# A change to a kernel

A Trainium2 kernel in raw Bass. Each change is traced through the code before it is run; then its result is given, and at the end why.

## The inputs

From the reference program:

~~~python
D_MODEL = 1024
BATCH = 1
SEQ = 512
DEPTH = 1
DEC_BATCH = 8
DEC_SEQ = 4
PAST_LEN = 4096
PAGE_SIZE = 128
GLA_HEADS = 4
GLA_DK = D_MODEL // 16
GLA_DV = D_MODEL // 8
GLA_QK = GLA_HEADS * GLA_DK
GLA_V = GLA_HEADS * GLA_DV
GLA_RANK = 16
GLA_TAU = 16.0
GLA_CHUNK = 64
M_HEADS = 4
M_DH = D_MODEL // 8
M_WIDTH = M_HEADS * M_DH
M_CHUNK = 64
CONV_W = 4
FORGET_BIAS = 3.0
R_WIDTH = D_MODEL // 2
R_BLOCKS = 8
R_BS = R_WIDTH // R_BLOCKS
R_C = 8.0
D_FF = 2816
FFN_CONV_W = 3
N_BRANCH = 3
EPS = 1e-6
IN_SIZES = (GLA_QK, GLA_QK, GLA_V, GLA_V, GLA_RANK,
            M_WIDTH, M_HEADS, M_HEADS, M_WIDTH,
            R_WIDTH, R_WIDTH,
            N_BRANCH * D_MODEL)
D_IN = sum(IN_SIZES)
D_BRANCH = GLA_V + M_WIDTH + R_WIDTH
kernel_name = 'hybrid_gla_mlstm_rglru_convffn_step'
~~~

The reference program's inputs, by name, type and shape:

~~~text
x_prompt: float32 [1, 512, 1024]
x_sample: float32 [8, 4, 1024]
state_gla_S: float32 [1, 8, 4, 64, 128]
state_mlstm_C: float32 [1, 8, 4, 128, 128]
state_mlstm_n: float32 [1, 8, 4, 128]
state_mlstm_m: float32 [1, 8, 4]
state_mlstm_conv: float32 [1, 8, 3, 512]
state_rglru_h: float32 [1, 8, 512]
state_rglru_conv: float32 [1, 8, 3, 512]
state_ffn_conv: float32 [1, 8, 2, 5632]
norm_mix_g: float32 [1, 1024]
w_in: float32 [1, 1024, 6680]
b_in: float32 [1, 6680]
w_gla_a2: float32 [1, 16, 256]
b_gla_a2: float32 [1, 256]
gla_norm_g: float32 [1, 512]
mlstm_conv_w: float32 [1, 4, 512]
mlstm_conv_b: float32 [1, 512]
w_mlstm_q: float32 [1, 4, 128, 128]
w_mlstm_k: float32 [1, 4, 128, 128]
w_mlstm_v: float32 [1, 4, 128, 128]
mlstm_norm_g: float32 [1, 512]
rglru_conv_w: float32 [1, 4, 512]
rglru_conv_b: float32 [1, 512]
w_rglru_r: float32 [1, 8, 64, 64]
b_rglru_r: float32 [1, 512]
w_rglru_i: float32 [1, 8, 64, 64]
b_rglru_i: float32 [1, 512]
rglru_lambda: float32 [1, 512]
w_branch: float32 [1, 1536, 1024]
w_out: float32 [1, 1024, 1024]
norm_ffn_g: float32 [1, 1024]
w_up: float32 [1, 1024, 5632]
ffn_conv_w: float32 [1, 3, 5632]
ffn_conv_b: float32 [1, 5632]
w_down: float32 [1, 2816, 1024]
norm_f_g: float32 [1024]
~~~

## The kernel

This version passes the check below. Parts that the changes do not touch are left out, as marked.

~~~python
from contextlib import ExitStack
import numpy as np
import concourse.bass as bass
from concourse import mybir
F32 = mybir.dt.float32
F32R = mybir.dt.float32r
ALU = mybir.AluOpType
ACT = mybir.ActivationFunctionType
X = mybir.AxisListType.X
P = 128
D_MODEL, SEQ, NB, LS = 1024, 512, 8, 4
TS = NB * LS
T = SEQ + TS
HT = T // 2
DK, DV, H = 64, 128, 4
RANK = 16
CHUNK = 64
NCH = SEQ // CHUNK
MCH = 128
NMC = SEQ // MCH
CW, FW = 4, 3
D_FF = 2816
NF = D_FF // P
KD = D_MODEL // P
# ... lines 25 to 33 left out
PW = CW - 1 + SEQ
SW = CW - 1 + LS
PADM = PW + NB * SW
CONVM = PADM - (CW - 1)
# ... lines 38 to 41 left out
U_SMALL, U_QKV, U_MU, U_RX, U_RY, U_GG, U_MO, U_GB = 0, 1, 9, 13, 17, 21, 25, 29
# ... lines 43 to 50 left out
P_G1, P_G2, P_GG, P_MG, P_MCW, P_MCB, P_RCW, P_RCB, P_BR, P_BI, P_LAM = 52, 60, 68, 72, 76, 92, 96, 112, 116, 120, 124
P_FW, P_FB, P_A2 = 128, 128 + 3 * 2 * NF, 128 + 4 * 2 * NF
PAR_N = P_A2 + 2
# ... lines 54 to 63 left out
def layer(nc, io):
    ctx = ExitStack()
    with ctx:
        sems = {}
        def s(name):
            if name not in sems:
                sems[name] = ctx.enter_context(nc.semaphore("s_" + name))
            return sems[name]
        BASE = 16512
        def at(name, shape, off, dt=F32):
            return nc.alloc_sbuf_tensor_at(name, shape, dt, offset=BASE + off)
# ... lines 75 to 78 left out
        RB = up32(553 * 4)
# ... lines 80 to 88 left out
        par = at("par", [P, PAR_N], o + 1024)
        cst = at("cst", [P, 8], o + 2272)
        o += 2304
        gv = at("gv", [P, H, T], o)
# ... lines 93 to 105 left out
        qk = at("qk", [P, 4, T], o)
        qz = at("qz", [P, 2, 2, T], o + 4 * TB)
# ... lines 108 to 113 stand in the diff
        gst = at("gst", [P, 2, P], o + 6 * TB + 2048)
        ogh = at("ogh", [P, H, T], o, F32R)
# ... lines 116 to 118 left out
        rx = at("rx", [P, 4, PADM], o)
        orh = at("orh", [P, 4, PADM], o, F32R)
        o += RXB
        ry = at("ry", [P, 4, T], o)
        orl = at("orl", [P, 4, T], o, F32R)
        ml = at("ml", [P, KD, T], o - RXB, F32R)
        o += 4 * TB
        pm = at("pm", [P, 4, PADM], o)
        xs2 = at("xs2", [TS, D_MODEL], o)
        o += RXB
        w0 = o
# ... lines 130 to 137 left out
        xp2 = at("xp2", [P, 4, D_MODEL], w0 + 8 * TB)
        rows = [at(f"row{i}", [4, 553], w0 + i * RB) for i in range(9)]
        rowf, lf, ra, rl0, ri0, rm, rF, rmm, rr = rows
        rowi = at("rowi", [4, T], w0 + 9 * RB)
        big = at("big", [P, T], w0 + 10 * RB)
# ... lines 143 to 149 stand in the diff
        junk = at("junk", [P, D_MODEL], m0_)
        gvt = at("gvt", [CHUNK, H, DV], m0_)
        ket = at("ket", [CHUNK, 2, P], m0_ + 2048)
        gat = at("gat", [CHUNK, H, CHUNK], m0_ + 3072)
        ot = at("ot", [CHUNK, H, DV], m0_ + 4096)
        on = at("on", [CHUNK, H, DV], m0_ + 6144)
# ... lines 156 to 165 left out
        bd = at("bd", [P, 2, 4, P], o + 11552)
        ch = at("ch", [P, NB, P], o + 11552)
        cols = at("cols", [P, 5, 100], o + 15648)
        ecol = at("ecol", [P, 5, 68], o + 17664)
        rowb = at("rowb", [4, T], o + 19040)
# ... lines 171 to 178 stand in the diff
        dcb = sml[:, 32:80]
        nt = sml[:, 80:112]
        c4 = sml[:, 112:116]
        mstat = sml[:, 116:126]
        h0t = sml[:, 128:160]
        gsum, grs = sml[:, 160:164], sml[:, 164:168]
        mden, mrec, msum, mrs = (sml[:, 168 + 4 * i:172 + 4 * i] for i in range(4))
        lz, lz2, lp = (sml[:, 184 + 4 * i:188 + 4 * i] for i in range(3))
# ... lines 187 to 205 left out
        fstat = at("fstat", [P, 10], f2 + 6016 + 2 * TB)
        assert BASE + f2 + 6016 + 2 * TB + 64 <= 229368
# ... lines 208 to 217 stand in the diff
        def halves(i):
            return pair(i).rearrange("p (a b) -> p a b", a=2)[:, :, 0:HT]
        def split(ap):
            return ap.rearrange("p (a b) -> p a b", a=2)
        def bank(i):
            return ps[:, i * 512:(i + 1) * 512]
        def sam(ap, width=SW):
            return ap.rearrange("p (b w) -> p b w", w=width)
# ... lines 226 to 230 left out
        def prompt_cols(k):
            return slice(CHUNK * k, CHUNK * (k + 1)) if k < NCH else slice(SEQ, T)
        def mcols(c):
            return slice(MCH * c, MCH * (c + 1)) if c < NMC else slice(SEQ, T)
        visits = {}
# ... lines 236 to 265 stand in the diff
        @block.sync
        def _(sp):
# ... lines 268 to 273 left out
            def load(slot, src, kt):
                sp.dma_start(stage[:, slot, 0:kt], src).then_inc(s(f"stage{slot}"), 16)
# ... lines 276 to 300 left out
            for n, name in enumerate(("w_rglru_r", "w_rglru_i")):
                for r in range(2):
                    src = io[name][0].rearrange("(t r) d e -> r d t e", r=2)[r]
# ... lines 304 to 306 left out
            for n in range(3):
                gates = tiles(w_in, C_GATE + GATE_OF[n] * D_MODEL, KD)
                rows_ = BRANCH_ROWS[n]
                outs = w_branch[rows_:rows_ + 512, :].rearrange("(k p) (m c) -> m p k c", p=P, c=P)
                u0 = U_GB + KD * n
                def pair_of_units(i):
                    for r in range(2):
                        slot = (u0 + r) % 2
# ... lines 315 to 351 left out
        def _(pool):
            done = [0]
            def then(ins):
                done[0] += 1
                ins.then_inc(s("pool_step"), 1)
                pool.wait_ge(s("pool_step"), done[0])
# ... lines 358 to 391 left out
        def _(pe):
            mm = nc.tensor.matmul
            def tr(out, in_, k):
                return nc.tensor.transpose(out, in_, ident[0:k, 0:k])
# ... lines 396 to 431 left out
            def v_a2(_):
# ... lines 433 to 440 left out
            def v_rows(_):
# ... lines 442 to 449 left out
            def v_gla(k):
# ... lines 451 to 458 left out
                if 1 <= k <= NCH + 1:
                    c = k - 1
                    n = CHUNK if c < NCH else TS
                    cs = prompt_cols(c)
# ... lines 463 to 479 left out
                if k <= NCH:
                    n = CHUNK if k < NCH else TS
                    cs = prompt_cols(k)
                    if k == 0:
                        pe.wait_ge(s("ke"), 1)
                        pe.wait_ge(s("evac"), U_MU)
                        pe.wait_ge(s("cols"), 1)
                        pe.wait_ge(s("ecol"), 1)
                    else:
                        pe.wait_ge(s("gvt"), k)
                        pe.wait_ge(s("gat"), k)
# ... lines 491 to 498 left out
                if 1 <= k <= NCH:
                    if k >= 2:
                        pe.wait_ge(s("t3_copied"), k - 1)
                    for j in range(2):
                        ins = mm(bank(7)[:, j * 256:(j + 1) * 256], ket[:, j, :], gvt[:, 2 * j:2 * j + 2, :],
                                 start=True, stop=True)
                    ins.then_inc(s("ds"), 1)
            def v_gd(h):
                pe.wait_ge(s("vb"), h + 1)
# ... lines 508 to 524 stand in the diff
                if i == 0:
                    pe.wait_ge(s("bd_in"), 64)
                    pe.wait_ge(s("ss_new"), H)
# ... lines 528 to 537 stand in the diff
                pe.wait_ge(s("or"), 4)
                pe.wait_ge(s("rg_copied"), 4)
                for i in range(4):
                    ins = tr(bank(4)[0:9, i * P:(i + 1) * P], rhn[:, i, :], P)
                ins.then_inc(s("state_tr"), 1)
            def v_mqk(_):
                pe.wait_ge(s("wq_in"), 48)
                pe.wait_ge(s("state_rows"), 3)
# ... lines 546 to 554 left out
            def v_mA(c):
                n = MCH if c < NMC else TS
                cs = mcols(c)
# ... lines 558 to 573 left out
            def v_mB(c):
# ... lines 575 to 609 left out
            def v_sI(h):
# ... lines 611 to 620 left out
                ins.then_inc(s("sI"), 1)
            def v_mout(_):
                pe.wait_ge(s("ch_new"), H)
                pe.wait_ge(s("m3_copied"), NMC + 1)
                for h in range(H):
                    tr(bank(4)[:, h * P:(h + 1) * P], ct[:, h, 0:P], P)
                tr(bank(5)[0:H, 0:P], ct[:, :, P], P)
# ... lines 628 to 634 stand in the diff
                for what, k in visits.get((u, part), []):
                    parts[what](k)
            def gb_unit(n, slot, hi, lo, u, between=None):
                pe.wait_ge(s("lo"), u + 1)
                pe.wait_ge(s("gate_ev"), n)
                gemm(halves(0), slot, 0, KT_IN, x_of(xh), x_of(xl)).then_inc(s("gate_mm"), 1)
# ... lines 641 to 643 left out
                gemm(halves(1), slot, KT_IN, 4, x_of(hi), x_of(lo)).then_inc(s("gemm"), 1)
            start()
            pe.wait_ge(s("xl"), KD)
            for u in range(U_GB):
                if u >= 2:
                    pe.wait_ge(s("evac"), u - 1)
                unit(u, u % 2, u % 2, xh, xl)
                visit(u, 0)
            pe.wait_ge(s("evac"), U_GB)
# ... lines 653 to 737 left out
        def _(act):
            func = nc.scalar.activation
            done = [0]
            def then(ins):
                done[0] += 1
                ins.then_inc(s("act_step"), 1)
                act.wait_ge(s("act_step"), done[0])
            eps, one = cst[:, 0:1], cst[:, 1:2]
            outs = [0]
            def store(dst, src, eng=None):
                outs[0] += 16
                (eng or act).dma_start(dst, src).then_inc(s("out"), 16)
            def hi(u):
                slot, kt = u % 2, kt_of(u)
# ... lines 752 to 759 left out
            def hi_at(k, u0, kt):
                slot = u0 % 2
# ... lines 762 to 801 left out
            def evac(u):
                src = halves(u % 2)
# ... lines 804 to 826 left out
                else:
                    i = u - U_MO
                    if i == 0:
                        act.wait_ge(s("og"), 1)
                        act.wait_ge(s("ss_new"), H)
                    ins = func(split(mo[:, i, :]), src, ACT.Sigmoid, bias=par[:, PB_MO + i:PB_MO + i + 1])
                ins.then_inc(s("evac"), 1)
            a2v = ps[:, 2048:4096].rearrange("p (j a b) -> p j a b", j=2, a=2)[:, :, :, 0:HT]
            def v_a2(_):
                act.wait_ge(s("a2"), 1)
# ... lines 837 to 849 stand in the diff
            def v_rows(_):
                act.wait_ge(s("cols"), 1)
                func(dcb, bank(5)[:, P:P + 48], ACT.Exp)
                func(ecol[:, 0:4, :], cols[:, 0:4, 32:100], ACT.Exp)
# ... lines 854 to 864 stand in the diff
                    func(dec[:, 16 * j:16 * j + NCH], bc[:, j, CHUNK - 1:SEQ:CHUNK], ACT.Exp, scale=1.0 / 16)
                    ins = func(dec[:, 16 * j + NCH:16 * j + 16], bc[:, j, SEQ + LS - 1:T:LS], ACT.Exp, scale=1.0 / 16)
                ins.then_inc(s("dec"), 1)
            def v_gla(k):
                if k >= 2:
# ... lines 870 to 872 left out
                    func(gv[:, :, prompt_cols(c)], bank(7)[:, 0:H * CHUNK].rearrange("p (h t) -> p h t", h=H)[:, :, 0:n],
                         ACT.Copy).then_inc(s("t3_copied"), 1)
                if 1 <= k <= NCH + 1:
                    c = k - 1
                    n = CHUNK if c < NCH else TS
                    act.wait_ge(s("t2"), c + 1)
                    if c:
                        act.wait_ge(s("on"), c)
                    func(ot[0:n], bank(6)[0:n].rearrange("p (h d) -> p h d", h=H), ACT.Copy).then_inc(s("ot"), 1)
                if k <= NCH:
# ... lines 883 to 886 left out
                    func(ket[0:n], bank(5)[0:n, 0:2 * P].rearrange("p (j d) -> p j d", j=2), ACT.Copy).then_inc(s("ket"), 1)
                    func(gvt[0:n], bank(4)[0:n].rearrange("p (h d) -> p h d", h=H), ACT.Copy).then_inc(s("gvt"), 1)
                if 1 <= k <= NCH + 1:
# ... lines 890 to 897 stand in the diff
                        store(io["p_gla_S"][0, 0].rearrange("(j r) k v -> r k j v", r=2)[r], gst[64 * r:64 * r + 64])
            def v_cs(w):
                act.wait_ge(s("state_tr"), w + 1)
                r = (rout, rout2)[w]
                func(r[:], bank(4 + w)[0:27], ACT.Copy).then_inc(s("state_rows"), 1)
                act.wait_ge(s("state_rows"), w + 1)
                name = ("mlstm_conv", "rglru_conv")[w]
# ... lines 905 to 941 stand in the diff
                    func(mcv[:, h, 0:SEQ], acc[:, 0:SEQ], ACT.Silu)
                    func(mcv[:, h, SEQ:T].rearrange("p (b t) -> p b t", t=LS),
                         acc[:, PW:PW + NB * SW].rearrange("p (b w) -> p b w", w=SW)[:, :, 0:LS], ACT.Silu).then_inc(s("mcv"), 1)
            def v_mqk(_):
                for h in range(H):
# ... lines 947 to 949 left out
                    func(split(mq[:, h, :]), halves(2), ACT.Copy).then_inc(s("mq"), 1)
                act.dma_start(ch_buf[0][:], io["state_mlstm_C"][0].rearrange("b h v k -> h v b k")[0])\
                   .then_inc(s("ch_in0"), 16)
            def v_mA(c):
                n = MCH if c < NMC else TS
                act.wait_ge(s("mA"), c + 1)
                if c:
                    act.wait_ge(s("mU"), min(c, NMC))
                for h in range(H):
                    func(kw[0:n, h, :], bank(4)[0:n, h * P:(h + 1) * P], ACT.Copy, scale=ecol[0:n, c, 64 + h:65 + h])
                func(vt[0:n, :, 0:P], bank(5)[0:n].rearrange("p (h d) -> p h d", h=H), ACT.Copy).then_inc(s("mkv"), 1)
                act.wait_ge(s("arg"), c + 1)
                for h in range(H):
                    ins = func(arg[0:n, h, 0:n], arg[0:n, h, 0:n], ACT.Exp, bias=cols[0:n, c, h:h + 1])
# ... lines 964 to 971 stand in the diff
                n = MCH if c < NMC else TS
                act.wait_ge(s("m3"), c + 1)
                func(mq[:, :, mcols(c)], bank(6).rearrange("p (h t) -> p h t", h=H)[:, :, 0:n], ACT.Copy)\
                    .then_inc(s("m3_copied"), 1)
            def v_sH(h):
                if h == 0:
                    act.wait_ge(s("mkv"), NMC + 1)
# ... lines 979 to 984 stand in the diff
                func(cts[:, :, 0:P], ps[:, 2048:3072].rearrange("p (b k) -> p b k", b=NB), ACT.Copy).then_inc(s("cts"), 1)
            def v_sI(h):
# ... lines 987 to 996 stand in the diff
                act.wait_ge(s("state_tr"), 4)
                act.wait_ge(s("hn"), NMC + 1)
                func(arg[:], bank(4).rearrange("p (h k) -> p h k", h=H), ACT.Copy).then_inc(s("state_rows"), 1)
                func(pt[0:NB * H, 0:2, :], bank(5)[0:NB * H, 0:2 * P].rearrange("p (a k) -> p a k", a=2), ACT.Copy)\
                    .then_inc(s("state_rows"), 1)
                act.wait_ge(s("state_rows"), 5)
# ... lines 1003 to 1017 stand in the diff
                for what, k in visits.get((u, part), []):
                    parts[what](k)
            for u in range(U_GB):
# ... lines 1021 to 1024 left out
            def gate(n, col):
# ... lines 1026 to 1028 left out
                func(split(sg[:]), halves(0), ACT.Sigmoid, bias=col).then_inc(s("gate_ev"), 1)
# ... lines 1030 to 1037 left out
            def gb_mlstm(i, r, hi_next):
# ... lines 1039 to 1041 left out
                func(mh[:, bass.ds(i * 2 + r, 1), :], mix[:, bass.ds(i * 2 + r, 1), :], ACT.Copy).then_inc(s("mh"), 1)
# ... lines 1043 to 1046 left out
            for r in range(2):
                i = KD // 2 - 1
                gate(i * 2 + (2 * KD + r), par[:, PB_GATE + KD + 2 * i + r:PB_GATE + KD + 2 * i + r + 1])
# ... lines 1050 to 1055 stand in the diff
                    m = bass.ds(i * 2 + r, 1)
                    act.wait_ge(s("x1"), i * 2 + (r + 1))
# ... lines 1058 to 1061 left out
            def up_hi(j):
# ... lines 1063 to 1065 left out
                func(dst[:, SEQ:T].rearrange("p (b t) -> p b t", t=LS),
                     fsam(hp[:, FPW:PADF])[:, :, 0:LS], ACT.Copy).then_inc(s("hh"), 1)
# ... lines 1068 to 1072 left out
            func(split(rstd[:]), halves(2), ACT.Sqrt, bias=eps, scale=1.0 / D_MODEL).then_inc(s("std"), 1)
# ... lines 1074 to 1087 left out
            for g in range(6):
                n = (8 if g < 5 else 2 * NF - 40) * P
                act.wait_ge(s("fns_tr"), g + 1)
                func(fout[:, 8 * g * P:8 * g * P + n], pair(2 + g % 2)[0:2 + 2 * NB, 0:n], ACT.Copy).then_inc(s("fout"), 1)
# ... lines 1092 to 1105 left out
            act.wait_ge(s("out"), outs[0])
        @block.vector
        def _(dve):
            v = nc.vector
            done = [0]
            def then(ins):
# ... lines 1112 to 1118 stand in the diff
                                                 op0=ALU.mult, op1=ALU.add)
                    if j < taps - 1:
                        then(ins)
                return ins
# ... lines 1123 to 1126 left out
            v.memset(bd[:], 0.0).then_inc(s("cleared"), 1)
# ... lines 1128 to 1134 left out
            v.tensor_copy(par[:], bank(4)[:, 0:PAR_N]).then_inc(s("par"), 1)
# ... lines 1136 to 1142 left out
            v.tensor_copy(nt, bank(5)[:, 224:256]).then_inc(s("par"), 1)
# ... lines 1144 to 1159 left out
            def v_a2(_):
# ... lines 1161 to 1178 left out
                v.scalar_tensor_tensor(out=c4, in0=lp, scalar=8.0, in1=lz2, op0=ALU.mult, op1=ALU.add).then_inc(s("c4"), 1)
# ... lines 1180 to 1182 left out
            def v_rows(_):
# ... lines 1184 to 1213 left out
                v.tensor_tensor(rr[:, NMC:NMC + NB], last[1], before[1], ALU.add).then_inc(s("rows"), 1)
# ... lines 1215 to 1217 left out
            def v_gprep(_):
                dve.wait_ge(s("evac"), U_MU)
                dve.wait_ge(s("decays"), 1)
                for r in range(2):
                    q = slice(64 * r, 64 * r + 64)
                    v.scalar_tensor_tensor(out=qz[q, :, r, :], in0=qk[q, 0:2, :], scalar=float(DK) ** -0.5, in1=g1[q],
                                           op0=ALU.mult, op1=ALU.mult).then_inc(s("qz"), 1)
                dve.wait_ge(s("qz"), 2)
                dve.wait_ge(s("decays"), 2)
                v.tensor_tensor(kd[:], qk[:, 2:4, :], kd[:], ALU.mult)
                for j in range(2):
                    v.tensor_tensor(g1[:, j, 0:SEQ].rearrange("p (c t) -> p c t", t=CHUNK),
                                    each(bc[:, j, CHUNK - 1:SEQ:CHUNK], CHUNK),
                                    bc[:, j, 0:SEQ].rearrange("p (c t) -> p c t", t=CHUNK), ALU.subtract)
                    ins = v.tensor_tensor(g1[:, j, SEQ:T].rearrange("p (c t) -> p c t", t=LS),
                                          each(bc[:, j, SEQ + LS - 1:T:LS], LS),
                                          bc[:, j, SEQ:T].rearrange("p (c t) -> p c t", t=LS), ALU.subtract)
                ins.then_inc(s("db"), 1)
                dve.wait_ge(s("ee"), 1)
                v.tensor_tensor(qk[:, 2:4, :], qk[:, 2:4, :], g1[:], ALU.mult).then_inc(s("ke"), 1)
            def v_gla(k):
                if k <= NCH:
# ... lines 1240 to 1247 left out
                    v.tensor_tensor(gat[0:n, :, 0:n], a, mask.unsqueeze(1).broadcast_to([n, H, n]), ALU.mult)\
                        .then_inc(s("gat"), 1)
# ... lines 1250 to 1267 left out
                if 1 <= k <= NCH + 1:
                    c = k - 1
                    n = CHUNK if c < NCH else TS
                    dve.wait_ge(s("ot"), c + 1)
# ... lines 1272 to 1290 stand in the diff
                    dve.wait_ge(s("t2"), NCH + 1)
                    dve.wait_ge(s("gvt"), NCH + 1)
# ... lines 1293 to 1299 left out
                v.tensor_tensor(ss[q, j], ss[q, j], ps[q, 2048:3072].rearrange("p (b v) -> p b v", b=NB), ALU.add)\
                    .then_inc(s("ss_new"), 1)
            def v_gfin(_):
                dve.wait_ge(s("evac"), U_MO)
                dve.wait_ge(s("t3_copied"), NCH + 1)
                for h in range(H):
                    ins = v.scalar_tensor_tensor(out=gv[:, h, :], in0=gv[:, h, :], scalar=par[:, P_GG + h:P_GG + h + 1],
                                                 in1=gg[:, h, :], op0=ALU.mult, op1=ALU.mult)
# ... lines 1308 to 1351 stand in the diff
                v.memset(vt[:, :, P:P + 1], 1.0)
                v.memset(ct[:], 0.0).then_inc(s("ct0"), 1)
                dve.wait_ge(s("ct0"), 1)
            def v_mqk(_):
# ... lines 1356 to 1358 left out
            def v_mA(c):
                n = MCH if c < NMC else TS
                dve.wait_ge(s("mA"), c + 1)
                if c:
                    dve.wait_ge(s("mB"), c)
                mask = negm[:] if c < NMC else negs[:]
                v.tensor_tensor(arg[0:n, :, 0:n], bank(7)[0:n].rearrange("p (h t) -> p h t", h=H)[:, :, 0:n],
                                mask.unsqueeze(1).broadcast_to([n, H, n]), ALU.add).then_inc(s("arg"), 1)
# ... lines 1367 to 1369 left out
            def head_out(c, n):
# ... lines 1371 to 1373 left out
                then(v.reciprocal(mrec[0:n], mden[0:n]))
                then(v.tensor_tensor(arg[0:n], num[0:n, :, 0:P], num[0:n, :, 0:P], ALU.mult))
                then(v.tensor_reduce(msum[0:n], arg[0:n], X, ALU.add))
# ... lines 1377 to 1382 stand in the diff
                dve.wait_ge(s("mB"), c + 1)
                if c:
# ... lines 1385 to 1396 left out
            def v_mC(c):
                if c < NMC:
# ... lines 1399 to 1403 left out
                    ins.then_inc(s("mC"), 1)
# ... lines 1405 to 1413 left out
            def v_sI(h):
# ... lines 1415 to 1420 left out
                dve.wait_ge(s("sI"), h + 1)
                v.tensor_tensor(nh, nh, bank(7)[:, 256:256 + NB], ALU.add)
                then(v.tensor_scalar(ti[0:TS, h, :], bank(6)[0:TS, 0:129], ecol[0:TS, NMC, h:h + 1], None, ALU.mult))
                v.tensor_tensor(num[0:TS, h, :], ti[0:TS, h, :], bank(7)[0:TS, 0:129], ALU.add).then_inc(s("snum"), 1)
                v.tensor_tensor(c_[:], c_[:], ps[:, 2048:3072].rearrange("p (b k) -> p b k", b=NB), ALU.add)\
                    .then_inc(s("ch_new"), 1)
            def v_sN(_):
                dve.wait_ge(s("snum"), H)
                dve.wait_ge(s("m3"), NMC)
                head_out(NMC, TS)
                v.nop().then_inc(s("num"), 1)
            def v_mfin(_):
                dve.wait_ge(s("evac"), U_GB)
                dve.wait_ge(s("m3_copied"), NMC + 1)
# ... lines 1435 to 1437 left out
                ins.then_inc(s("gated"), 1)
                dve.wait_ge(s("branch_hi"), 2)
                dve.wait_ge(s("mqk_mm"), 2 * H)
# ... lines 1441 to 1448 stand in the diff
                    parts[what](k)
            for u in range(U_GB):
                visit(u, 0)
            def mixed(n, u, dst, add):
# ... lines 1453 to 1459 left out
                v.tensor_tensor(dst, dst, sg[:], ALU.add).then_inc(s("br_ev"), 1)
# ... lines 1461 to 1464 left out
            with dve.Fori(0, KD // 2) as i:
                for r in range(2):
                    n = i * 2 + (2 * KD + r)
                    m = bass.ds(i * 2 + r, 1)
# ... lines 1469 to 1475 stand in the diff
            v.memset(up[:, :, 0:FW - 1], 0.0)
            v.memset(ssa[:], 0.0).then_inc(s("ssa"), 1)
            def residual(k, r):
# ... lines 1479 to 1481 left out
                v.tensor_tensor(split(x), split(x), halves(r), ALU.add).then_inc(s("x1"), 1)
                dve.wait_ge(s("x1"), k * 2 + (r + 1))
                dve.wait_ge(s("sq"), k * 2 + (r + 1))
                v.tensor_tensor(ssa[:], ssa[:], hp[:, 0:T], ALU.add).then_inc(s("ssa"), 1)
                dve.wait_ge(s("xh2"), k * 2 + (r + 1))
                g = par[:, bass.ds(k * 2 + (P_G2 + r), 1)] if not isinstance(k, int) else par[:, P_G2 + 2 * k + r:P_G2 + 2 * k + r + 1]
                v.scalar_tensor_tensor(out=xl[:, m, :].rearrange("p a t -> p (a t)"), in0=x, scalar=g,
                                       in1=xh[:, m, :].rearrange("p a t -> p (a t)").bitcast(F32),
                                       op0=ALU.mult, op1=ALU.subtract).then_inc(s("xl2"), 1)
# ... lines 1491 to 1501 left out
            def up_tile(j, r):
                f = j + NF * r
                dve.wait_ge(s("gemm"), j * 2 + (U_UP + r + 1))
                src, row = halves(r), up[:, r, :]
# ... lines 1506 to 1565 left out
def kernel(**inputs):
# ... lines 1567 to 1569 left out
    arrays, io = {}, {}
    for name, value in inputs.items():
        a = np.ascontiguousarray(value)
        arrays[name] = a
        io[name] = nc.dram_tensor(name, a.shape, mybir.dt.from_np(a.dtype), kind="ExternalInput").ap()
    for name, shape in _shapes():
        io[name] = nc.dram_tensor(name, shape, F32, kind="ExternalOutput").ap()
# ... lines 1577 to 1579 left out
~~~

## The check

Each version is built for the chip and then run in the instruction-level simulator with its race detector on. The run must end, and the outputs must be finite and agree with the reference within bounds. A version can fail by a data race, a semaphore race, a deadlock, NaN or inf, wrong values, a read of memory that it has not written, or a refusal by the build. The simulator fills memory that was never written with NaN and refuses most reads of bytes that still belong to an earlier tile. The race detector takes semaphore waits and drains, with what follows from them, as order. Queue order serves between TensorE's matmuls and transposes, except in the row-tile case below; on another engine it does not order a compute instruction's write after an earlier compute instruction's read, whatever the distance. It also counts as data races, when nothing orders them, two engines on one PSUM bank and 32-partition quadrant, reads included; two matmuls from different row tiles of one tiling mode into one bank and quadrant; and two Pool instructions in which different Q7 cores both read or both write the same 16 partitions, the cores being counted from each operand's start partition. A wait on an engine's compute instruction covers its earlier compute instructions. Most reads of SBUF or PSUM bytes last written under another tensor's name are refused, padding included.

## Change 1, to the kernel above

~~~diff
--- before.py
+++ after.py
@@ -108,6 +108,8 @@
         mix = at("mix", [P, KD, T], o)
         o += 8 * TB
         g1 = at("g1", [P, 2, T], o)
+        rout = at("rout", [27, 512], o)
+        rout2 = at("rout2", [27, 512], o + 2048)
         kd = at("kd", [P, 2, T], o + 2 * TB)
         bc = at("bc", [P, 2, T], o + 4 * TB)
         gsq = at("gsq", [P, H, P], o + 6 * TB)
@@ -143,7 +145,7 @@
         ss = at("ss", [P, 2, NB, P], w0)
         vb = at("vb", [TS, NB, P], w0 + 8192)
         qb = at("qb", [P, 2, 2, NB, TS], w0 + 12288)
-        rt = [at(f"rt{i}", [P, PADM], w0 + i * 2304) for i in range(6)]
+        rt = [at(f"rt{i}", [P, PADM], w0 + 12288 + i * 2304) for i in range(6)]
         cts = at("cts", [P, NB, P + 1], w0)
         kwb = at("kwb", [TS, NB, P], w0 + 4128)
         m0_ = w0 + 12 * TB
@@ -171,8 +173,9 @@
         ga = at("ga", [RANK, T], o + 21216)
         sg = at("sg", [P, T], o + 21216)
         sml = at("sml", [P, 208], o + 23392)
-        ns = at("ns", [P, 4, 27], o + 24224)
-        o += 24672
+        ns = at("ns", [P, 2, 4, 27], o + 21216)
+        rhn = at("rhn", [P, 4, 9], o + 24224)
+        o += 24384
         assert BASE + o <= 229368, (BASE + o, 229368)
         ch_buf = [ch, at("ch1", [P, NB, P], w0 - RXB), at("ch2", [P, NB, P], w0 - RXB + 4096)]
         dec = sml[:, 0:32]
@@ -208,10 +211,7 @@
         fout = at("fout", [2 + 2 * NB, 2 * D_FF], 36864)
         gfb = at("gfb", [P, D_MODEL], 36864 + 22528)
         yo = at("yo", [P, 2, D_MODEL], 36864 + 26624)
-        rout = at("rout", [27, 512], w0 + 13824)
-        rout2 = at("rout2", [27, 512], w0 + 13824 + 2048)
-        rhn = at("rhn", [P, 4, 9], w0 + 13824 + 4096)
-        hrow = at("hrow", [9, 512], w0 + 13824 + 4096 + 160)
+        hrow = at("hrow", [9, 512], w0 + 8192)
         ps = ctx.enter_context(nc.psum_tensor("ps", [P, 8 * 512], F32))
         def pair(i):
             return ps[:, i * 1024:(i + 1) * 1024]
@@ -236,30 +236,33 @@
         def plan(u, part, *what):
             visits.setdefault((u, part), []).extend(what)
         plan(1, 0, ("a2", 0))
+        plan(3, 0, ("decays", 0))
         plan(5, 0, ("rows", 0))
         plan(8, 0, ("gprep", 0))
         for k in range(NCH + 3):
             plan(10 + k, 0, ("gla", k))
-        plan(20, 0, ("cs", 0), ("cs", 1))
         for h in range(H):
-            plan(21 + h, 0, ("gd", h))
+            plan(20 + h, 0, ("gd", h))
+        plan(23, 0, ("csn", 0), ("rgc", 0))
         plan(24, 0, ("gfin", 0))
-        plan(24, 0, ("rg", 0))
-        for i in range(1, 4):
-            plan(24 + i, 0, ("rg", i))
-        plan(28, 0, ("rh", 0))
-        plan(28, 0, ("mprep", 0))
-        plan(31, 0, ("mqk", 0))
-        slots = [(u, p) for u in range(32, U_GB + 2 * KD) for p in (1, 0)]
+        for i in range(4):
+            plan(24 + 2 * i, 0, ("rg", i))
+            plan(25 + 2 * i, 0, ("rgo", i))
+        plan(27, 0, ("cs", 0), ("cs", 1))
+        plan(31, 0, ("rh", 0))
+        plan(32, 1, ("mprep", 0))
+        plan(32, 0, ("mqk", 0))
+        slots = [(u, p) for u in range(33, U_GB + 2 * KD) for p in (1, 0)]
         seq = []
         for c in range(NMC):
-            seq += [("mA", c), ("mB", c), ("mC", c)]
-        seq += [("mA", NMC)]
+            seq += [[("mA", c)], [("mB", c)], [("mC", c)]]
+        seq += [[("mA", NMC)]]
         for h in range(H):
-            seq += [("sH", h), ("sI", h)]
-        seq += [("sN", 0), ("mC", NMC), ("mout", 0), ("mfin", 0)]
-        for at_, what in zip(slots, seq):
-            plan(*at_, what)
+            seq += [[("sH", h)], [("sI", h)]]
+        seq[-1].append(("sN", 0))
+        seq += [[("mC", NMC)], [("mout", 0), ("mfin", 0)]]
+        for slot, steps in zip(slots, seq):
+            plan(*slot, *steps)
         assert len(slots) >= len(seq)
         ctx.enter_context(nc.allow_non_contiguous_dma(reason="a few small states and biases"))
         block = ctx.enter_context(nc.Block())
@@ -508,17 +511,16 @@
                 if h:
                     pe.wait_ge(s("ss_new"), h)
                 else:
-                    pe.wait_ge(s("state_rows"), 2)
+                    pe.wait_ge(s("gvt"), NCH + 1)
+                    pe.wait_ge(s("gat"), NCH + 1)
                 for g in range(2):
                     ins = mm(bank(4 + g), ket[0:TS, h // 2, :], vb[:, 4 * g:4 * g + 4, :], start=True, stop=True)
                 ins.then_inc(s("sds"), 1)
             def v_cs(w):
-                pe.wait_ge(s("ns"), w + 1)
-                if w == 0:
-                    pe.wait_ge(s("gvt"), NCH + 1)
-                    pe.wait_ge(s("gat"), NCH + 1)
+                pe.wait_ge(s("ns"), 1)
+                pe.wait_ge(s("rg_copied"), 2)
                 for i in range(4):
-                    ins = tr(bank(4 + w)[0:27, i * P:(i + 1) * P], ns[:, i, :], P)
+                    ins = tr(bank(4 + w)[0:27, i * P:(i + 1) * P], ns[:, w, i, :], P)
                 ins.then_inc(s("state_tr"), 1)
             def v_rg(i):
                 pe.wait_ge(s("xc"), i + 1)
@@ -528,10 +530,12 @@
                     pe.wait_ge(s("t3_copied"), NCH + 1)
                 else:
                     pe.wait_ge(s("rg_copied"), i)
+                if i == 2:
+                    pe.wait_ge(s("state_rows"), 2)
                 for w in range(2):
                     for r in range(2):
                         n = CONVM // 2
-                        ins = mm(bank(4 + 2 * w + r)[:, 0:n], bd[:, w, i, :], rt[0][:, r * n:(r + 1) * n],
+                        ins = mm(bank(4 + 2 * w + r)[:, 0:n], bd[:, w, i, :], rt[i % 2][:, r * n:(r + 1) * n],
                                  start=True, stop=True)
                 ins.then_inc(s("rg_mm"), 1)
             def v_rh(_):
@@ -628,7 +632,7 @@
                 tr(bank(5)[0:NB * H, P:2 * P], nt, P).then_inc(s("state_tr"), 1)
             def nothing(_):
                 pass
-            parts = {"a2": v_a2, "rows": v_rows, "gprep": nothing, "gla": v_gla, "gd": v_gd, "gfin": nothing,
+            parts = {"a2": v_a2, "csn": nothing, "decays": nothing, "rgc": nothing, "rgo": nothing, "rows": v_rows, "gprep": nothing, "gla": v_gla, "gd": v_gd, "gfin": nothing,
                      "cs": v_cs, "rg": v_rg, "rh": v_rh, "mprep": nothing, "mqk": v_mqk, "mA": v_mA, "mB": v_mB,
                      "mC": v_mC, "sH": v_sH, "sI": v_sI, "sN": nothing, "mout": v_mout, "mfin": nothing}
             def visit(u, part):
@@ -837,13 +841,14 @@
                 for j in range(2):
                     func(split(g1[:, j, :]), a2v[:, j], ACT.Abs, bias=par[:, P_A2 + j:P_A2 + j + 1]).then_inc(s("g_abs"), 1)
                 act.wait_ge(s("g_abs"), 2)
+                func(lz, par[:, P_LAM:P_LAM + 4], ACT.Abs)
                 then(func(ra[:, 0:T], rowf[:, 0:T], ACT.Abs))
-                then(func(g1[:], g1[:], ACT.Exp, scale=-1.0))
+                func(g1[:], g1[:], ACT.Exp, scale=-1.0)
+                func(lz, lz, ACT.Exp, scale=-1.0).then_inc(s("lam"), 1)
                 then(func(ra[:, 0:T], ra[:, 0:T], ACT.Exp, scale=-1.0))
                 func(g1[:], g1[:], ACT.Ln, bias=one).then_inc(s("g_ln"), 1)
                 func(ra[:, 0:T], ra[:, 0:T], ACT.Ln, bias=one[0:4]).then_inc(s("row_ln"), 1)
-                then(func(lz, par[:, P_LAM:P_LAM + 4], ACT.Abs))
-                func(lz, lz, ACT.Exp, scale=-1.0).then_inc(s("lam"), 1)
+            def v_decays(_):
                 act.wait_ge(s("bc"), 2)
                 func(g1[:], bc[:], ACT.Exp, scale=1.0 / 16).then_inc(s("decays"), 1)
                 func(kd[:], bc[:], ACT.Exp, scale=-1.0 / 16).then_inc(s("decays"), 1)
@@ -854,11 +859,11 @@
                 func(ecol[0:TS, 4, :], cols[0:TS, 4, 32:100], ACT.Exp).then_inc(s("ecol"), 1)
                 store(io["p_mlstm_m"].rearrange("l b h -> h (l b)"), rm[:, SEQ:SEQ + 1])
                 store(io["s_mlstm_m"].rearrange("l b h -> h (l b)"), rm[:, SEQ + 5:SEQ + 5 * NB + 1:5])
+            def v_gprep(_):
                 act.wait_ge(s("out"), outs[0])
                 for h in range(H):
                     act.dma_start(ss[64 * (h % 2):64 * (h % 2) + 64, h // 2], io["state_gla_S"][0].rearrange("b h k v -> h k b v")[h])\
                        .then_inc(s("ss_in"), 16)
-            def v_gprep(_):
                 act.wait_ge(s("db"), 1)
                 func(g1[:], g1[:], ACT.Exp, scale=1.0 / 16).then_inc(s("ee"), 1)
                 for j in range(2):
@@ -890,8 +895,7 @@
                     c = k - 1
                     n = CHUNK if c < NCH else TS
                     act.wait_ge(s("gsum"), c + 1)
-                    then(func(grs[0:n], gsum[0:n], ACT.Ln, bias=eps[0:n], scale=1.0 / DV))
-                    func(grs[0:n], grs[0:n], ACT.Exp, scale=-0.5).then_inc(s("grs"), 1)
+                    func(grs[0:n], gsum[0:n], ACT.Sqrt, bias=eps[0:n], scale=1.0 / DV).then_inc(s("grs"), 1)
                 if k == NCH:
                     act.wait_ge(s("gstate"), NCH)
                     for r in range(2):
@@ -905,37 +909,36 @@
                 store(io["p_" + name][0, 0], r[0:3])
                 store(io["s_" + name][0].rearrange("b w c -> (b w) c"), r[3:27])
             def v_gfin(_):
-                act.wait_ge(s("ss_new"), H)
-                for h in range(H):
-                    store(io["s_gla_S"][0].rearrange("b h k v -> h k b v")[h], ss[64 * (h % 2):64 * (h % 2) + 64, h // 2])
-                act.wait_ge(s("out"), outs[0])
-                act.nop().then_inc(s("stored"), 1)
                 act.wait_ge(s("gated"), 1)
                 func(ogh[:], gv[:], ACT.Copy).then_inc(s("branch_hi"), 1)
+                act.wait_ge(s("ss_new"), H)
+                for h in range(H):
+                    store(io["s_gla_S"][0].rearrange("b h k v -> h k b v")[h], ss[64 * (h % 2):64 * (h % 2) + 64, h // 2])
             def v_rg(i):
                 act.wait_ge(s("rg_mm"), i + 1)
                 if i:
-                    act.wait_ge(s("or"), i)
+                    act.wait_ge(s("rg_o"), i)
                 c0 = CONVM // 2
                 v = [pair(2 + w).rearrange("p (a b) -> p a b", a=2)[:, :, 0:c0] for w in range(2)]
-                func(rt[1][:, 0:CONVM].rearrange("p (a b) -> p a b", a=2), v[0], ACT.Sigmoid, bias=par[:, P_BR + i:P_BR + i + 1])
-                func(rt[2][:, 0:CONVM].rearrange("p (a b) -> p a b", a=2), v[1], ACT.Sigmoid, bias=par[:, P_BI + i:P_BI + i + 1])\
+                func(rt[2][:, 0:CONVM].rearrange("p (a b) -> p a b", a=2), v[0], ACT.Sigmoid, bias=par[:, P_BR + i:P_BR + i + 1])
+                func(rt[3][:, 0:CONVM].rearrange("p (a b) -> p a b", a=2), v[1], ACT.Sigmoid, bias=par[:, P_BI + i:P_BI + i + 1])\
                     .then_inc(s("rg_copied"), 1)
                 act.wait_ge(s("rg_copied"), i + 1)
                 act.wait_ge(s("c4"), 1)
-                then(func(rt[1][:, 0:CONVM], rt[1][:, 0:CONVM], ACT.Tanh, scale=c4[:, i:i + 1]))
-                func(rt[3][:, 0:CONVM], rt[1][:, 0:CONVM], ACT.Sqrt).then_inc(s("rg_u"), 1)
+                then(func(rt[2][:, 0:CONVM], rt[2][:, 0:CONVM], ACT.Tanh, scale=c4[:, i:i + 1]))
+                func(rt[4][:, 0:CONVM], rt[2][:, 0:CONVM], ACT.Sqrt).then_inc(s("rg_u"), 1)
+            def v_rgo(i):
                 act.wait_ge(s("rg_o"), i + 1)
-                func(orh[:, i, 0:T], rt[4][:, 0:T], ACT.Copy).then_inc(s("orh"), 1)
+                func(orh[:, i, 0:T], rt[5][:, 0:T], ACT.Copy).then_inc(s("orh"), 1)
             def v_rh(_):
                 act.wait_ge(s("state_tr"), 3)
                 func(hrow[:], bank(4)[0:9], ACT.Copy).then_inc(s("state_rows"), 1)
                 act.wait_ge(s("state_rows"), 3)
                 store(io["p_rglru_h"][0], hrow[0:1])
                 store(io["s_rglru_h"][0], hrow[1:9])
+            def v_mprep(_):
                 act.wait_ge(s("out"), outs[0])
                 act.nop().then_inc(s("stored"), 1)
-            def v_mprep(_):
                 for h in range(H):
                     act.wait_ge(s("mconv"), h + 1)
                     acc = macc[h % 2]
@@ -964,8 +967,7 @@
                 ins.then_inc(s("mE"), 1)
             def rms_of(c, n):
                 act.wait_ge(s("msum"), c + 1)
-                then(func(mrs[0:n], msum[0:n], ACT.Ln, bias=eps[0:n], scale=1.0 / P))
-                func(mrs[0:n], mrs[0:n], ACT.Exp, scale=-0.5).then_inc(s("mrs"), 1)
+                func(mrs[0:n], msum[0:n], ACT.Sqrt, bias=eps[0:n], scale=1.0 / P).then_inc(s("mrs"), 1)
             def v_mB(c):
                 rms_of(c, MCH)
             def v_mC(c):
@@ -979,6 +981,10 @@
                     for q in (1, 2):
                         act.dma_start(ch_buf[q][:], io["state_mlstm_C"][0].rearrange("b h v k -> h v b k")[q])\
                            .then_inc(s(f"ch_in{q}"), 16)
+                if h == 1:
+                    act.wait_ge(s("ch_out"), 16)
+                    act.dma_start(ch_buf[0][:], io["state_mlstm_C"][0].rearrange("b h v k -> h v b k")[3])\
+                       .then_inc(s("ch_in3"), 16)
                 act.wait_ge(s("ch_tr"), h + 1)
                 if h:
                     act.wait_ge(s("sI"), h)
@@ -987,10 +993,6 @@
                 act.wait_ge(s("ch_new"), h + 1)
                 act.dma_start(io["s_mlstm_C"][0].rearrange("b h v k -> h v b k")[h], ch_buf[h % 3][:])\
                    .then_inc(s("ch_out"), 16)
-                if h == 0:
-                    act.wait_ge(s("ch_out"), 16)
-                    act.dma_start(ch_buf[0][:], io["state_mlstm_C"][0].rearrange("b h v k -> h v b k")[3])\
-                       .then_inc(s("ch_in3"), 16)
             def v_sN(_):
                 rms_of(NMC, TS)
             def v_mout(_):
@@ -1003,15 +1005,13 @@
                 store(io["p_mlstm_C"][0, 0].rearrange("h v k -> v h k"), arg[:])
                 store(io["p_mlstm_n"][0, 0], pt[0:H, 0, :])
                 store(io["s_mlstm_n"][0].rearrange("b h k -> (b h) k"), pt[0:NB * H, 1, :])
-                act.wait_ge(s("out"), outs[0])
-                act.nop().then_inc(s("stored"), 1)
             def v_mfin(_):
                 act.wait_ge(s("ch_out"), 64)
                 act.wait_ge(s("gated"), 2)
                 func(omh[:], mq[:], ACT.Copy).then_inc(s("branch_hi"), 1)
             def nothing(_):
                 pass
-            parts = {"a2": v_a2, "rows": v_rows, "gprep": v_gprep, "gla": v_gla, "gd": nothing, "gfin": v_gfin,
+            parts = {"a2": v_a2, "csn": nothing, "decays": v_decays, "rgc": nothing, "rgo": v_rgo, "rows": v_rows, "gprep": v_gprep, "gla": v_gla, "gd": nothing, "gfin": v_gfin,
                      "cs": v_cs, "rg": v_rg, "rh": v_rh, "mprep": v_mprep, "mqk": v_mqk, "mA": v_mA, "mB": v_mB,
                      "mC": v_mC, "sH": v_sH, "sI": v_sI, "sN": v_sN, "mout": v_mout, "mfin": v_mfin}
             def visit(u, part):
@@ -1050,6 +1050,8 @@
                 hi(U_OUT + r)
                 act.wait_ge(s("br_ev"), 3 * KD - 1 + r)
                 func(mh[:, 2 * i + r, :], mix[:, 2 * i + r, :], ACT.Copy).then_inc(s("mh"), 1)
+            act.wait_ge(s("out"), outs[0])
+            act.nop().then_inc(s("stored"), 1)
             with act.Fori(0, KD // 2) as i:
                 for r in range(2):
                     hi_at(i, U_OUT + 2 + r, KT_IN)
@@ -1112,7 +1114,7 @@
                 done[0] += 1
                 ins.then_inc(s("dve_step"), 1)
                 dve.wait_ge(s("dve_step"), done[0])
-            def conv(out, row, n, taps, w, b, bias):
+            def conv(out, row, n, taps, w, b):
                 then(v.tensor_scalar(out, row[:, 0:n], w(0), b, ALU.mult, ALU.add))
                 for j in range(1, taps):
                     ins = v.scalar_tensor_tensor(out=out, in0=row[:, j:j + n], scalar=w(j), in1=out,
@@ -1272,19 +1274,17 @@
                     then(v.tensor_tensor(gsq[0:n], ot[0:n], ot[0:n], ALU.mult))
                     v.tensor_reduce(gsum[0:n], gsq[0:n], X, ALU.add).then_inc(s("gsum"), 1)
                     dve.wait_ge(s("grs"), c + 1)
+                    then(v.reciprocal(grs[0:n], grs[0:n]))
                     if c:
                         dve.wait_ge(s("t3"), c)
                     v.tensor_tensor(on[0:n], ot[0:n], each(grs[0:n], DV), ALU.mult).then_inc(s("on"), 1)
-            def v_cs(w):
-                src = (pm, rx)[w]
-                if w == 0:
-                    dve.wait_ge(s("evac"), U_RY)
-                if w:
-                    dve.wait_ge(s("state_tr"), w)
-                for i in range(4):
-                    v.tensor_copy(ns[:, i, 0:3], src[:, i, SEQ:PW])
-                    ins = v.tensor_copy(ns[:, i, 3:27].rearrange("p (b w) -> p b w", w=3),
-                                        sam(src[:, i, PW:PADM])[:, :, LS:SW])
+            def v_csn(_):
+                dve.wait_ge(s("evac"), U_RY)
+                for w, src in enumerate((pm, rx)):
+                    for i in range(4):
+                        v.tensor_copy(ns[:, w, i, 0:3], src[:, i, SEQ:PW])
+                        ins = v.tensor_copy(ns[:, w, i, 3:27].rearrange("p (b w) -> p b w", w=3),
+                                            sam(src[:, i, PW:PADM])[:, :, LS:SW])
                 ins.then_inc(s("ns"), 1)
             def v_gd(h):
                 if h == 0:
@@ -1308,44 +1308,45 @@
                 ins.then_inc(s("gated"), 1)
                 dve.wait_ge(s("branch_hi"), 1)
                 v.tensor_tensor(ogl[:], gv[:], ogh[:].bitcast(F32), ALU.subtract).then_inc(s("og"), 1)
+            def v_rgc(i):
+                dve.wait_ge(s("evac"), U_RY)
+                if i == 0:
+                    dve.wait_ge(s("t2"), NCH + 1)
+                conv(rt[i % 2][:, 0:CONVM], rx[:, i, :], CONVM, CW, lambda j: par[:, P_RCW + 4 * j + i:P_RCW + 4 * j + i + 1],
+                     par[:, P_RCB + i:P_RCB + i + 1]).then_inc(s("xc"), 1)
+                dve.wait_ge(s("xc"), i + 1)
             def v_rg(i):
-                n = CONVM
-                xc, u, gi, b, r, a = (t[:, 0:n] for t in rt)
-                dve.wait_ge(s("evac"), U_GG)
-                if i == 0:
-                    dve.wait_ge(s("stored"), 1)
-                    dve.wait_ge(s("state_rows"), 2)
-                conv(xc, rx[:, i, :], n, CW, lambda j: par[:, P_RCW + 4 * j + i:P_RCW + 4 * j + i + 1],
-                     par[:, P_RCB + i:P_RCB + i + 1], None).then_inc(s("xc"), 1)
-                dve.wait_ge(s("xc"), i + 1)
+                if i < 3:
+                    v_rgc(i + 1)
+                xc = rt[i % 2][:, 0:CONVM]
+                a, h, b, r = (t[:, 0:CONVM] for t in rt[2:])
                 dve.wait_ge(s("rg_u"), i + 1)
-                if i:
-                    dve.wait_ge(s("orh"), i)
-                then(v.tensor_scalar(r, u, 1.0, None, ALU.add))
+                then(v.tensor_scalar(r, a, 1.0, None, ALU.add))
                 then(v.reciprocal(r, r))
-                then(v.scalar_tensor_tensor(out=a, in0=u, scalar=1.0, in1=r, op0=ALU.subtract, op1=ALU.mult, reverse0=True))
+                then(v.scalar_tensor_tensor(out=a, in0=a, scalar=1.0, in1=r, op0=ALU.subtract, op1=ALU.mult, reverse0=True))
+                v.tensor_tensor(h, h, xc, ALU.mult)
                 then(v.scalar_tensor_tensor(out=b, in0=b, scalar=2.0, in1=r, op0=ALU.mult, op1=ALU.mult))
-                then(v.tensor_tensor(gi, gi, xc, ALU.mult))
-                then(v.tensor_tensor(b, b, gi, ALU.mult))
-                then(v.memset(rt[5][:, PW - 1:PW - 1 + 7 * NB:SW], 0.0))
-                then(v.tensor_copy(rt[3][:, PW - 1:PW - 1 + 7 * NB:SW], h0t[:, NB * i:NB * i + NB]))
-                then(v.tensor_tensor_scan(u, a, b, 0.0, ALU.mult, ALU.add))
-                v.tensor_copy(rhn[:, i, 0:1], rt[1][:, SEQ - 1:SEQ])
-                v.tensor_copy(rhn[:, i, 1:9], rt[1][:, PW + LS - 1:PADM:SW])
-                v.tensor_tensor(rt[4][:, 0:SEQ], rt[1][:, 0:SEQ], ry[:, i, 0:SEQ], ALU.mult)
-                v.tensor_tensor(rt[4][:, SEQ:T].rearrange("p (b t) -> p b t", t=LS), sam(rt[1][:, PW:PADM])[:, :, 0:LS],
+                then(v.tensor_tensor(b, b, h, ALU.mult))
+                v.memset(rt[2][:, PW - 1:PW - 1 + 7 * NB:SW], 0.0)
+                then(v.tensor_copy(rt[4][:, PW - 1:PW - 1 + 7 * NB:SW], h0t[:, NB * i:NB * i + NB]))
+                then(v.tensor_tensor_scan(h, a, b, 0.0, ALU.mult, ALU.add))
+                v.tensor_copy(rhn[:, i, 0:1], h[:, SEQ - 1:SEQ])
+                v.tensor_copy(rhn[:, i, 1:9], rt[3][:, PW + LS - 1:PADM:SW])
+                v.tensor_tensor(r[:, 0:SEQ], h[:, 0:SEQ], ry[:, i, 0:SEQ], ALU.mult)
+                v.tensor_tensor(r[:, SEQ:T].rearrange("p (b t) -> p b t", t=LS), sam(rt[3][:, PW:PADM])[:, :, 0:LS],
                                 ry[:, i, SEQ:T].rearrange("p (b t) -> p b t", t=LS), ALU.mult).then_inc(s("rg_o"), 1)
                 dve.wait_ge(s("rg_o"), i + 1)
+            def v_rgo(i):
                 dve.wait_ge(s("orh"), i + 1)
-                v.tensor_tensor(orl[:, i, :], rt[4][:, 0:T], orh[:, i, 0:T].bitcast(F32), ALU.subtract).then_inc(s("or"), 1)
+                v.tensor_tensor(orl[:, i, :], rt[5][:, 0:T], orh[:, i, 0:T].bitcast(F32), ALU.subtract).then_inc(s("or"), 1)
             def v_mprep(_):
-                dve.wait_ge(s("stored"), 2)
+                dve.wait_ge(s("stored"), 1)
                 for h in range(H):
                     if h >= 2:
                         dve.wait_ge(s("mcv"), h - 1)
                     conv(macc[h % 2][:, 0:CONVM], pm[:, h, :], CONVM, CW,
                          lambda j: par[:, P_MCW + 4 * j + h:P_MCW + 4 * j + h + 1],
-                         par[:, P_MCB + h:P_MCB + h + 1], None).then_inc(s("mconv"), 1)
+                         par[:, P_MCB + h:P_MCB + h + 1]).then_inc(s("mconv"), 1)
                 dve.wait_ge(s("og"), 1)
                 for h in range(H):
                     v.tensor_copy(mus[:, h, :].rearrange("p (b t) -> p b t", t=LS), sam(pm[:, h, PW:PADM])[:, :, CW - 1:SW])
@@ -1377,6 +1378,7 @@
                 then(v.tensor_tensor(msum[0:n], msum[0:n], mrec[0:n], ALU.mult))
                 v.tensor_tensor(msum[0:n], msum[0:n], mrec[0:n], ALU.mult).then_inc(s("msum"), 1)
                 dve.wait_ge(s("mrs"), c + 1)
+                then(v.reciprocal(mrs[0:n], mrs[0:n]))
                 then(v.tensor_tensor(mrec[0:n], mrec[0:n], mrs[0:n], ALU.mult))
                 v.tensor_tensor(ti[0:n, :, 0:P], num[0:n, :, 0:P], each(mrec[0:n], P), ALU.mult).then_inc(s("hn"), 1)
             def v_mB(c):
@@ -1441,8 +1443,8 @@
                 v.tensor_tensor(oml[:], mq[:], omh[:].bitcast(F32), ALU.subtract).then_inc(s("om"), 1)
             def nothing(_):
                 pass
-            parts = {"a2": v_a2, "rows": v_rows, "gprep": v_gprep, "gla": v_gla, "gd": v_gd, "gfin": v_gfin,
-                     "cs": v_cs, "rg": v_rg, "rh": nothing, "mprep": v_mprep, "mqk": v_mqk, "mA": v_mA, "mB": v_mB,
+            parts = {"a2": v_a2, "csn": v_csn, "decays": nothing, "rgc": v_rgc, "rgo": v_rgo, "rows": v_rows, "gprep": v_gprep, "gla": v_gla, "gd": v_gd, "gfin": v_gfin,
+                     "cs": nothing, "rg": v_rg, "rh": nothing, "mprep": v_mprep, "mqk": v_mqk, "mA": v_mA, "mB": v_mB,
                      "mC": v_mC, "sH": v_sH, "sI": v_sI, "sN": v_sN, "mout": nothing, "mfin": v_mfin}
             def visit(u, part):
                 for what, k in visits.get((u, part), []):
@@ -1469,7 +1471,7 @@
                     mixed(n, i * 2 + (U_GB + 2 * KD + r), mix[:, m, :].rearrange("p a t -> p (a t)"), True)
                     dve.wait_ge(s("mh"), i * 2 + (r + 1))
                     v.tensor_tensor(ml[:, m, :], mix[:, m, :], mh[:, m, :].bitcast(F32), ALU.subtract).then_inc(s("ml"), 1)
-            dve.wait_ge(s("stored"), 3)
+            dve.wait_ge(s("stored"), 2)
             for j in range(KD):
                 dve.wait_ge(s("xt_tr"), j + 1)
                 v.tensor_copy(xt[:, j, :], pair(2 + j % 2)[:, 0:T]).then_inc(s("xt"), 1)
~~~

### Trace

1. Inventory, in diff order.
- `rout`, `rout2` move to the offset of `g1`.
- `rt[0..5]` start at w0+12288.
- `ns` becomes [P,2,4,27] over `ga`/`sg`. `rhn` follows `sml`. `hrow` moves to w0+8192.
- The plan adds `decays`, `csn`, `rgc` and `rgo`, moves `cs` to visit 27 and shifts the mLSTM slots.
- PE: waits for `gd`, `cs` and `rg`; the matmul reads `rt[i % 2]`.
- ACT: `lz` order, `v_decays`, the `out` wait moved to `gprep`, Sqrt for `grs`/`mrs`, `gfin` order, `rgo`, the fourth `ch` load moved, `stored` moved.
- DVE: `conv` signature, two reciprocals, `v_csn`, `v_rgc`, a new `rg` chain, `stored` counts.

2. Sizes. T = 512+32 = 544, so TB = 2176. `rt` ends at w0+12288+6*2304 = w0+26112, and `m0_` = w0+12*2176 = w0+26112, so they touch without overlap. `ns` is 2*4*27*4 = 864 bytes from o+21216, inside the 2176 of `sg`. `sml` ends at 23392+832 = 24224, where `rhn` takes 144 bytes to 24368, below 24384. The total shrinks by 288 bytes.

3. Do the `lz` calls race? Abs on `lz` comes before `then(func(ra..., Abs))`, whose wait covers it. The Exp on `lz` follows that wait. The `g1` Exp is covered by the next `then` on `ra` before the Ln. Closed.

4. `rt` over `qb`. `qb` is w0+12288 to w0+16384, under `rt0` and `rt1`. `v_rgc(0)` runs at visit 23 and waits `t2` >= NCH+1 = 9, the last GLA product, before it writes `rt0`. Closed, for `rt1` also.

5. The ring `rt[i%2]`. In `v_rg(0)` DVE calls `v_rgc(1)` into `rt1`. In `v_rg(1)` it writes `rt0`, which PE read in `rg(0)`; DVE passed `rg_u` >= 1 there, and ACT reached that through `rg_mm` >= 1. DVE's own read of xc is covered by `rg_o` >= 1. For i=3 no conv runs. ACT overwrites `rt2..rt4` only after `rg_o` >= i. Closed. DVE's rewrite of `rt5` in `rg(3)` after its own read in `rgo(2)` has no conv between; `mixed` stands between them, and its deciding lines are left out.

6. PSUM for `cs`. At visit 27 PE transposes into banks 4 and 5 after `rg_copied` >= 2, so ACT has read the outputs of `rg(1)`. `rg(2)` at visit 28 waits `state_rows` >= 2, so both copies are done. `rh` uses bank 4 after `rg_copied` >= 4. Closed. `ns` is written by `v_csn` in one pass, one increment, and PE waits `ns` >= 1.

7. `rm` store against `qb`. The `out` wait moved from `v_rows` (visit 5) to `v_gprep` (visit 8), after `evac` reaches 9. `rm` is row5, and its stored columns sit near w0+13248, inside `qb`. Whether the writer of `qb` can start before that wait depends on lines left out. No finding rests on it.

8. `rout` and `rout2`. `g1`, `kd`, `bc` and `ogh` all stand between the same two changes of `o`, and `ogh = at("ogh", [P, H, T], o, F32R)` spans 4*2176 = 8704 bytes from that `o`. `rout` is bytes 0 to 2047 and `rout2` bytes 2048 to 4095, on partitions 0 to 26. They cover head 0 of `ogh` (0 to 2175) and most of head 1 there. Is `ogh` dead when they are written?

9. Order on ACT. `plan(24, 0, ("gfin", 0))` runs `func(ogh[:], gv[:], ACT.Copy)` at visit 24. `plan(27, 0, ("cs", 0), ("cs", 1))` runs `func(r[:], bank(4 + w)[0:27], ACT.Copy)` at visit 27, three units later. Before the change `rout` was at w0+13824, clear of `ogh`. DVE's read of `ogh` for `ogl` is safe: `evac` at U_MO = 25 has `act.wait_ge(s("og"), 1)`, which precedes visit 27. So the overwrite is ordered, not a race with that read.

10. Who reads `ogh` afterwards? The branch products run from U_GB = 29 through `gemm(halves(1), slot, KT_IN, 4, x_of(hi), x_of(lo))`. `ogh` and `ogl` are the split of the gated GLA output. The choice of branch per n is left out, but `or` reaches 4 only at visit 31, on which PE waits in `v_rh` there, and the mLSTM output comes after unit 33, so GLA is the branch that can be first at unit 29. No printed line writes `ogh` again: `branch_hi` gets 1 from `gfin` and its second count from `omh`. At unit 29 PE therefore reads partitions 0 to 26 of heads 0 and 1, last written as `rout`/`rout2`. The check refuses most reads of bytes last written under another tensor's name. The values would be wrong too.

11. Other places. `hrow` at w0+8192 lies on dead `vb`. `ss` stores are waited by `out` in ACT `v_mprep`, before `stored` 1. `stored` reaches 2 after the gate units, matching `dve.wait_ge(s("stored"), 2)`. The fourth `ch` load waits `ch_out` >= 16 in `sH(1)`, after `sI(0)` stored slot 0, so no cycle. Reciprocal of the Sqrt gives the same factor as Exp of -0.5 Ln. `sN` now shares the slot of `sI(3)`, and PE's part is nothing.

12. Weighing. The clobber of `ogh` happens on every schedule and is met at the first branch unit. The possible races of steps 5 and 7 rest on unseen lines. The forecast is a refused read of `ogh` bytes that hold `rout`.

Verdict before the run: it reads memory that it has not written, or goes out of bounds (chance of passing: 6 in 100).

### Result

The version failed with a data race.

~~~text
RaceCondition: Single-core race (core 0)
WRITE(ogl_81) without proper synchronization with prior op READ(gst_79) that updates s_out to 48, but this WRITE only waited on s_out >= 32. The prior op is SDMA packets on HWDGE queue of Activation (qActDynamicHW) engines 0,1,2,3,4,5,6,7,8,9,10,11,12,13,14,15 (#39 on engine 0).
Prior Instruction I-5812 : ACT DMACopy wait:S[s_gstate]>=8 out=[dt.float32@p_gla_S_set:[[128, 64], [16384, 2], [1, 128]]] in=[dt.float32@gst_79_set:[[256, 64], [128, 2], [1, 128]]] queue=qActDynamicHW mode=Copy oob_is_err=True cce_op=AluOpType.bypass single_packet=False ant_dge_precooked=False  update:S[s_out]+=16
Current Instruction I-6896 : DVE TensorTensor wait:S[s_branch_hi]>=1 out=[dt.float32r@ogl_81_set:[[2176, 128], [1, 2176]]] in=[dt.float32@gv_58_set:[[2176, 128], [1, 2176]], dt.float32@ogh_80_set:[[2176, 128], [1, 2176]]] op=AluOpType.subtract  update:S[s_og]++1
~~~

## Trying a fix

The message says the DVE write of `ogl` meets the second `gst` store: it raises `s_out` to 48, while the write's waits give only `s_out` >= 32. The 32 is the two `rm` stores awaited in `v_gprep`; the two `gst` stores bring 64. `ogl` likely spans the 6 * TB + 2048 of `gst`. Moving `v_gfin`'s stores below `branch_hi` and dropping its `out` wait opened the race. ACT must await 64 before `branch_hi`, which `ogl` already awaits. `v_mout` lost the same wait; `v_mfin` gets one, since its layout is unseen. Steps 8 to 10 also hold: `rout` and `rout2` destroy `ogh`. They fit in dead `vb`, w0+8192 to w0+12288, if `hrow` waits for their stores. For step 5, `or` orders the reuse of `rt5`.

~~~diff
--- before.py
+++ after.py
@@ -109,6 +109,4 @@
         o += 8 * TB
         g1 = at("g1", [P, 2, T], o)
-        rout = at("rout", [27, 512], o)
-        rout2 = at("rout2", [27, 512], o + 2048)
         kd = at("kd", [P, 2, T], o + 2 * TB)
         bc = at("bc", [P, 2, T], o + 4 * TB)
@@ -212,4 +210,6 @@
         gfb = at("gfb", [P, D_MODEL], 36864 + 22528)
         yo = at("yo", [P, 2, D_MODEL], 36864 + 26624)
+        rout = at("rout", [27, 512], w0 + 8192)
+        rout2 = at("rout2", [27, 512], w0 + 8192 + 2048)
         hrow = at("hrow", [9, 512], w0 + 8192)
         ps = ctx.enter_context(nc.psum_tensor("ps", [P, 8 * 512], F32))
@@ -910,4 +910,5 @@
                 store(io["s_" + name][0].rearrange("b w c -> (b w) c"), r[3:27])
             def v_gfin(_):
+                act.wait_ge(s("out"), outs[0])
                 act.wait_ge(s("gated"), 1)
                 func(ogh[:], gv[:], ACT.Copy).then_inc(s("branch_hi"), 1)
@@ -932,4 +933,5 @@
                 func(orh[:, i, 0:T], rt[5][:, 0:T], ACT.Copy).then_inc(s("orh"), 1)
             def v_rh(_):
+                act.wait_ge(s("out"), outs[0])
                 act.wait_ge(s("state_tr"), 3)
                 func(hrow[:], bank(4)[0:9], ACT.Copy).then_inc(s("state_rows"), 1)
@@ -1008,4 +1010,5 @@
             def v_mfin(_):
                 act.wait_ge(s("ch_out"), 64)
+                act.wait_ge(s("out"), outs[0])
                 act.wait_ge(s("gated"), 2)
                 func(omh[:], mq[:], ACT.Copy).then_inc(s("branch_hi"), 1)
@@ -1322,4 +1325,6 @@
                 a, h, b, r = (t[:, 0:CONVM] for t in rt[2:])
                 dve.wait_ge(s("rg_u"), i + 1)
+                if i:
+                    dve.wait_ge(s("or"), i)
                 then(v.tensor_scalar(r, a, 1.0, None, ALU.add))
                 then(v.reciprocal(r, r))
~~~

At `v_gfin` the count is 64, so `ogl` follows both `gst` stores. `rout` and `rout2` end at w0+12288, where `rt` begins, and PE's `state_tr` covers its earlier `vb` reads. `hrow` follows both row stores. Every added wait is for work already issued, so no cycle arises. The risk is in left-out aliases: a weight load or an mLSTM tile could meet the new place before `stored` 1, or `qb` may meet the `rm` store. Chance of passing: 66 in 100.

The patched version passed the check.

The run confirms the patch as a whole; it was not run on a chip. The `out` wait in `v_gfin` cures the named race. "the second `gst` store" is false: 32 + 16 = 48 is the first store, and the second makes 64. No run tested the other hunks alone. The wait in `v_mfin` is a guess at left-out lines; it gives up the overlap of the `v_mout` stores with the `omh` copy. For i = 1 and 2 the `or` wait adds nothing to the conv's own waits.

## Why change 1 failed

The deciding rule comes from the DMA page of the Trainium skill: the ordering available is the completion semaphore at its full count. Before the change, `v_gfin` waited for every issued store ahead of its `ogh` copy, so the chain through `branch_hi` carried the end of both `gst` reads to DVE. On a chip a late store could therefore send `ogl` bytes to `p_gla_S`. The stores are issued at visit 18 and `ogl` is written at visit 24, so the harm is possible rather than certain (not run).

The trace in hindsight. Step 1 noted only "`gfin` order", and no step said that `v_gfin` had lost its `out` wait. Step 9 quoted `func(ogh[:], gv[:], ACT.Copy)` and tested later readers of `ogh`. It never asked which DMAs still read the region when `ogh` and `ogl` are first written. Step 7 followed the moved `out` wait only backwards, to `rm`. The printed stores from `gst` come after that wait, and in the failing version the next printed `out` wait is in `v_mprep`, at visit 32. `gst` is placed from the same `o` as `ogh`, beyond its end, so its split partner `ogl` was the natural suspect. The line that places `ogl` is left out; that it meets `gst` is shown by the message.

The second fault named in steps 8 to 10, `rout` and `rout2` on `ogh`, follows from the printed offsets and the order of the visits, but the run stopped before it (not run). The patched version does not have it: `rout` now starts at w0 + 8192.

Step 5 left the reuse of `rt5` in `rg(3)` open, because the lines of `mixed` are left out. The patched version adds `dve.wait_ge(s("or"), i)` before that rewrite; whether the failing version needed it is not shown (not run).

To carry over. When a change removes or moves a wait on a shared store counter, sum the increments up to each later overwrite and check that every outstanding DMA reading that region is covered, including buffers aliased by the second half of a hi/lo pair.
